# A change to a kernel

A Trainium2 kernel in Tile for eight cores. Each change is traced through the code before it is run; then its result is given, and at the end why.

## The inputs

From the reference program:

~~~python
D_MODEL = 1024
BATCH = 1
SEQ = 256
DEPTH = 1
N_MIXERS = 3
N_LAYERS_A = len(range(0, DEPTH, N_MIXERS))
N_LAYERS_B = len(range(1, DEPTH, N_MIXERS))
N_LAYERS_C = len(range(2, DEPTH, N_MIXERS))
RMS_EPS = 1e-6
N_MOD = 6
FFN_HIDDEN = -(-8 * D_MODEL // (3 * 256)) * 256
NSA_HEAD_DIM = 64
NSA_HEADS = D_MODEL // NSA_HEAD_DIM
NSA_KV_GROUPS = 4
NSA_HEADS_PER_GROUP = NSA_HEADS // NSA_KV_GROUPS
CMP_LEN = 32
CMP_STRIDE = 16
CMP_HIDDEN = 2 * NSA_HEAD_DIM
SEL_LEN = 64
SEL_TOPK = 16
WINDOW = 512
NSA_Q_BLOCK = SEL_LEN
NSA_SCALE = NSA_HEAD_DIM ** -0.5
SEL_BIG = 1e9
NSA_IN = NSA_HEADS * NSA_HEAD_DIM + 6 * NSA_KV_GROUPS * NSA_HEAD_DIM + 3 * NSA_HEADS
RWKV_HEAD_DIM = 64
RWKV_HEADS = D_MODEL // RWKV_HEAD_DIM
DECAY_LORA = 64
AAA_LORA = 64
GATE_LORA = 128
RWKV_GN_EPS = 64e-5
POOL_WINDOWS = (2, 4, 8, 16)
POOL_GROUPS = len(POOL_WINDOWS)
POOL_GROUP_DIM = D_MODEL // POOL_GROUPS
kernel_name = "hybrid_nsa_rwkv7_pool_adaln_trunk"
~~~

The reference program's inputs, by name, type and shape, before any split over the cores:

~~~text
x: bfloat16 [1, 256, 1024]
c: bfloat16 [1, 1024]
ada_w: bfloat16 [1, 1024, 6144]
ada_b: bfloat16 [1, 6144]
norm_mix_w: bfloat16 [1, 1024]
norm_ffn_w: bfloat16 [1, 1024]
ffn_w_gate: bfloat16 [1, 1024, 2816]
ffn_w_up: bfloat16 [1, 1024, 2816]
ffn_w_down: bfloat16 [1, 2816, 1024]
nsa_w_in: bfloat16 [1, 1024, 2608]
nsa_cmp_pos: bfloat16 [1, 2, 32, 64]
nsa_cmp_w1: bfloat16 [1, 2, 2048, 128]
nsa_cmp_w2: bfloat16 [1, 2, 128, 64]
nsa_qk_norm: bfloat16 [1, 4, 64]
nsa_w_out: bfloat16 [1, 1024, 1024]
rwkv_mu: bfloat16 [0, 6, 1024]
rwkv_w_rkv: bfloat16 [0, 3, 1024, 1024]
rwkv_w0: bfloat16 [0, 1024]
rwkv_wd_a: bfloat16 [0, 1024, 64]
rwkv_wd_b: bfloat16 [0, 64, 1024]
rwkv_a0: bfloat16 [0, 1024]
rwkv_wa_a: bfloat16 [0, 1024, 64]
rwkv_wa_b: bfloat16 [0, 64, 1024]
rwkv_wg_a: bfloat16 [0, 1024, 128]
rwkv_wg_b: bfloat16 [0, 128, 1024]
rwkv_k_k: bfloat16 [0, 1024]
rwkv_k_a: bfloat16 [0, 1024]
rwkv_r_k: bfloat16 [0, 16, 64]
rwkv_ln_w: bfloat16 [0, 1024]
rwkv_ln_b: bfloat16 [0, 1024]
rwkv_w_out: bfloat16 [0, 1024, 1024]
pool_w: bfloat16 [0, 4, 256, 256]
pool_b: bfloat16 [0, 1024]
pool_scale: bfloat16 [0, 1024]
~~~

## The kernel

This version passes the check below.

~~~python
import numpy as np
import concourse.bass as bass
from concourse import mybir
BF = mybir.dt.bfloat16
F32 = mybir.dt.float32
FH = mybir.dt.float16
AF = mybir.ActivationFunctionType
OP = mybir.AluOpType
AX = mybir.AxisListType
G8 = [list(range(8))]
ALL = ("core_a", "core_b", "hbm")
NEG = -1.0e30
def input_shard_spec():
    return {
        "x": (None, ALL, None),
        "c": (None, ALL),
        "ada_w": (None, ALL, None),
        "norm_ffn_w": (None, ALL),
        "ffn_w_gate": (None, None, ALL),
        "ffn_w_up": (None, None, ALL),
        "ffn_w_down": (None, ALL, None),
        "nsa_cmp_w1": (None, "hbm", None, None),
        "nsa_cmp_pos": (None, "hbm", None, None),
        "nsa_w_out": (None, None, ALL),
    }
def kernel(tc, ins, outs):
    nc = tc.nc
    act = nc.scalar.activation
    acopy = nc.scalar.copy
    V = nc.vector
    P = nc.gpsimd
    mm = nc.tensor.matmul
    SYNC = mybir.DependencyInfo(mybir.DependencyClass.Sync, mybir.DependencyReason.DATA)
    slopes_np = np.array([[2.0 ** (-8.0 * (2 * r + h + 1) / 16.0) for h in range(2)] for r in range(8)], np.float32)
    slopes_d = nc.inline_tensor(slopes_np, name="alibi_slopes")
    with (
        tc.sbuf_pool(name="sb", bufs=1) as sb,
        tc.psum_pool(name="ps", bufs=7) as ps,
        tc.psum_pool(name="pw", bufs=1) as pwp,
        nc.allow_non_contiguous_dma(reason="weight slices"),
        nc.allow_low_precision(reason="bf16 operands"),
        tc.manual_schedule(),
    ):
        def T(shape, dt, name):
            return sb.tile(shape, dt, name=name)
        def PS(shape, dt=F32, name="p"):
            return ps.tile(shape, dt, name=name, tag="ps")
        def hold(dma, on):
            tc.add_manual_dep(dma.ins, on.ins.name, SYNC, reason="queue order")
        xna = [T([128, 8, 128], FH, "xna%d" % i) for i in range(2)]
        xta = T([128, 8, 32], BF, "xta")
        m_all = T([128, 8, 16], F32, "m_all")
        hall = T([128, 8, 16], BF, "hall")
        oall = [T([128, 8, 128], BF, "oall%d" % t) for t in range(2)]
        m2a = T([128, 8, 4], F32, "m2a")
        xs2 = [T([128, 8, 128 + t], BF, "xs2_%d" % t) for t in range(2)]
        ssa = [T([8, 128], F32, "ssa%d" % t) for t in range(2)]
        ya = [T([128, 8, 128], BF, "ya%d" % t) for t in range(2)]
        za = [T([128, 8, 128], BF, "za%d" % t) for t in range(2)]
        landing = xna + [xta, m_all, hall, m2a] + oall + xs2 + ssa + ya + za
        x_sb = T([32, 1024], BF, "x_sb")
        nc.sync.dma_start(out=x_sb[:], in_=ins["x"][0])
        nc.scalar.preload_act_table_set("natural_log_exp_and_others")
        ada_m = T([128, 2048], BF, "ada_m")
        nc.sync.dma_start(out=ada_m[:], in_=ins["ada_w"][0][:, 0:2048])
        c_sb = T([128, 1], BF, "c_sb")
        nc.scalar.dma_start(out=c_sb[:], in_=ins["c"][0].rearrange("(p o) -> p o", o=1))
        rows = T([56, 128], BF, "rows")
        nc.scalar.dma_start(out=rows[0:48, :], in_=ins["ada_b"][0].rearrange("(a b) -> a b", b=128))
        nc.scalar.dma_start(out=rows[48:56, :], in_=ins["norm_mix_w"][0].rearrange("(a b) -> a b", b=128))
        pid = nc.sync.partition_id()
        g64 = (pid // 2) * 64
        w_in = ins["nsa_w_in"][0].rearrange("(k p) c -> p k c", p=128)
        wc = T([128, 8, 64], BF, "wc")
        nc.sync.dma_start(out=wc[:], in_=w_in[:, :, bass.ds(g64 + (pid % 2) * 256 + 1024, 64)])
        wq = T([128, 8, 128], BF, "wq")
        for i in range(2):
            nc.sync.dma_start(out=wq[:, 4 * i:4 * i + 4, :], in_=w_in[:, 4 * i:4 * i + 4, bass.ds(pid * 128, 128)])
        slp = T([128, 2], F32, "slp")
        nc.sync.dma_start(out=slp[:], in_=slopes_d[bass.ds(pid, 1), :].broadcast_to([128, 2]))
        rowq = T([4, 128], BF, "rowq")
        V.memset(rowq[:], 0.0)
        qkn = ins["nsa_qk_norm"][0]
        pos8 = T([8, 256], BF, "pos8")
        ident = T([128, 128], BF, "ident")
        P.memset(ident[:], 1.0)
        P.affine_select(out=ident[:], in_=ident[:], compare_op=OP.is_equal, fill=0.0, base=0,
                        pattern=[[-1, 128]], channel_multiplier=1)
        jj = T([128, 256], F32, "jj")
        P.iota(jj[:], pattern=[[1, 256]], base=0, channel_multiplier=0, allow_small_or_imprecise_dtypes=True)
        jc = T([128, 16], F32, "jc")
        P.iota(jc[:], pattern=[[16, 16]], base=31, channel_multiplier=0, allow_small_or_imprecise_dtypes=True)
        identh = T([128, 128], FH, "identh")
        P.tensor_copy(identh[:], ident[:])
        wz = T([128, 512], BF, "wz")
        V.memset(wz[:], 0.0)
        om = T([128, 1], BF, "om")
        V.memset(om[:], 1.0 / 1024)
        ones8 = T([8, 128], F32, "ones8")
        V.memset(ones8[:], 1.0)
        eps = T([128, 1], F32, "eps")
        V.memset(eps[:], 1e-6)
        bd64 = T([128, 128], BF, "bd64")
        V.memset(bd64[:], 0.0)
        V.memset(bd64[0:64, 0:64], 1.0 / 64)
        V.memset(bd64[64:128, 64:128], 1.0 / 64)
        prc = T([128, 2, 2, 64], FH, "prc")
        V.memset(prc[:], 0.0)
        hvv = T([128, 192], BF, "hvv")
        V.memset(hvv[:], 0.0)
        hid = T([128, 16], BF, "hid")
        V.memset(hid[:], 0.0)
        pidv = nc.vector.partition_id()
        g2v = (pidv // 2) * 2
        wps = pwp.tile([128, 512], F32, name="wps")
        def warm(n, w=128):
            for _ in range(n):
                mm(wps[:, 0:w], lhsT=wz[:, 0:128], rhs=wz[:, 0:w], start=True, stop=True)
        with tc.collective(replica_groups=G8, shared_outs=[t[:] for t in landing], sems=len(landing)) as cc:
            sems = list(cc.sems)
            def gather(dst, src, **pat):
                sem = sems.pop()
                inc = cc.remote_dma_broadcast_einops(dst, src, remote_sem=sem, **pat)
                cc.wait_inc(sem, inc, acquire=[dst])
            warm(19)
            ss = T([32, 2], F32, "ss")
            xjk = T([32, 2, 512], BF, "xjk")
            V.tensor_tensor_reduce(out=xjk[:, 0, :], in0=x_sb[:, 0:512], in1=x_sb[:, 0:512], op0=OP.mult, op1=OP.add,
                                   scale=1.0 / 1024, scalar=1e-6, accum_out=ss[:, 0:1])
            act(xjk[:, 1, :], x_sb[:, 512:1024], AF.Square, scale=1.0 / 32, accum_out=ss[:, 1:2])
            ce = T([128, 1], F32, "ce")
            V.tensor_scalar(ce[:], c_sb[:], -80.0, None, op0=OP.max)
            rt = T([32, 1], F32, "rt")
            act(rt[:], ss[:, 1:2], AF.Ln, bias=ss[:, 0:1])
            act(rt[:], rt[:], AF.Exp, scale=-0.5)
            act(ce[:], ce[:], AF.Exp, scale=-1.0)
            warm(10)
            dg = T([32, 32], FH, "dg")
            V.tensor_scalar(dg[:], identh[0:32, 0:32], rt[:], None, op0=OP.mult)
            V.tensor_scalar(ce[:], ce[:], 1.0, None, op0=OP.add)
            V.reciprocal(ce[:], ce[:])
            cact = T([128, 1], BF, "cact")
            V.tensor_tensor(cact[:], ce[:], c_sb[:], OP.mult)
            pxn = PS([128, 2, 4, 32], F32, "pxn")
            for k in range(8):
                mm(pxn[:, k // 4, k % 4, :], lhsT=x_sb[:, k * 128:(k + 1) * 128], rhs=dg[:], start=True, stop=True)
            prow = PS([128, 64], BF, "prow")
            nc.tensor.transpose(prow[:, 0:56], rows[:], ident[0:56, 0:56])
            pm = PS([128, 16], F32, "pm")
            for j in range(16):
                mm(pm[:, j:j + 1], lhsT=ada_m[:, j * 128:(j + 1) * 128], rhs=cact[:], start=True, stop=True)
            cols = T([128, 56], F32, "cols")
            xn_own = T([128, 2, 128], FH, "xn_own")
            xn_op = V.tensor_copy(xn_own[:], pxn[:].rearrange("p a k f -> p a (k f)"))
            V.tensor_copy(cols[:], prow[:, 0:56])
            nmw = cols[:, 48:56]
            m_own = T([128, 16], F32, "m_own")
            V.scalar_tensor_tensor(m_own[:], cols[:, 0:16], 0.125, pm[:], op0=OP.mult, op1=OP.add)
            gather(m_all[:], m_own[:], repeat="R p f -> S p R f")
            for i in range(2):
                gather(xna[i][:], xn_own[:, i, :], repeat="R p f -> S p R f")
            bj = T([128, 2, 256], F32, "bj")
            bias0 = T([128, 2, 128], F32, "bias0")
            biasc = T([128, 2, 2, 16], F32, "biasc")
            warm(24)
            wk = T([128, 8, 128], BF, "wk")
            for i in range(2):
                d = nc.sync.dma_start(out=wk[:, :, 64 * i:64 * i + 64], in_=w_in[:, :, bass.ds(g64 + (1536 + 512 * i), 64)])
                hold(d, xn_op)
            nc.sync.dma_start(out=rowq[0:2, :].rearrange("p (a d) -> p a d", a=2),
                              in_=qkn[0:2, :].unsqueeze(1).broadcast_to([2, 2, 64]))
            nc.sync.dma_start(out=rowq[2:3, :], in_=qkn[2:4, :].rearrange("a d -> (a d)").unsqueeze(0))
            nc.sync.dma_start(out=pos8[:], in_=ins["nsa_cmp_pos"][0, 0].rearrange("(i a) d -> i (a d)", a=4))
            w1 = T([128, 8, 2, 128], BF, "w1")
            w_1 = ins["nsa_cmp_w1"][0, 0].rearrange("(lg p e) m -> p lg e m", p=128, e=2)
            for i in range(2):
                nc.sync.dma_start(out=w1[:, 4 * i:4 * i + 4, :, :], in_=w_1[:, 4 * i:4 * i + 4, :, :])
            wv = T([128, 8, 176], BF, "wv")
            nc.sync.dma_start(out=wv[:, :, 128:176], in_=w_in[:, :, 2560:2608])
            for i in range(2):
                nc.sync.dma_start(out=wv[:, :, 64 * i:64 * i + 64], in_=w_in[:, :, bass.ds(g64 + (1792 + 512 * i), 64)])
            w2 = T([128, 2, 64], BF, "w2")
            nc.sync.dma_start(out=w2[:], in_=ins["nsa_cmp_w2"][0].rearrange("a p d -> p a d"))
            nfw = T([128, 1], BF, "nfw")
            nc.sync.dma_start(out=nfw[:], in_=ins["norm_ffn_w"][0].rearrange("(p o) -> p o", o=1))
            xs = T([128, 8, 256], FH, "xs")
            mod = T([128, 16], F32, "mod")
            s1 = T([128, 8], F32, "s1")
            def xmod(k, eng):
                i = xna[k // 4][:, :, 32 * (k % 4):32 * (k % 4) + 32]
                o = xs[:, k, :].rearrange("p (r f) -> p r f", r=8)
                if eng is None:
                    act(o, i, AF.Identity, scale=s1[:, k:k + 1], bias=mod[:, k:k + 1])
                else:
                    eng.tensor_scalar(o, i, s1[:, k:k + 1], mod[:, k:k + 1], op0=OP.mult, op1=OP.add)
            wcd = T([128, 8, 2, 32], BF, "wcd")
            V.tensor_copy(wcd[:], wc[:].rearrange("p k (d e) -> p k e d", e=2))
            V.tensor_reduce(mod[:], m_all[:].rearrange("p r f -> p f r"), axis=AX.X, op=OP.add)
            V.scalar_tensor_tensor(s1[:], mod[:, 8:16], 1.0, nmw, op0=OP.add, op1=OP.mult)
            for k, eng in ((0, V), (1, None), (2, P), (3, V), (4, V), (5, None), (6, P), (7, V)):
                xmod(k, eng)
            KO = (0, 3, 1, 2, 4, 7, 5, 6)
            for h in range(2):
                P.tensor_scalar(bj[:, h, :], jj[:], slp[:, h:h + 1], None, op0=OP.mult)
            for h in range(2):
                P.affine_select(out=bias0[:, h, :], in_=bj[:, h, 0:128], compare_op=OP.is_ge, fill=NEG, base=0,
                                pattern=[[-1, 128]], channel_multiplier=1)
                P.affine_select(out=bj[:, h, 128:256], in_=bj[:, h, 128:256], compare_op=OP.is_ge, fill=NEG, base=0,
                                pattern=[[-1, 128]], channel_multiplier=1)
            P.memset(biasc[:, 1, :, 15:16], NEG)
            for h in range(2):
                for t in range(2):
                    n = 15 + (t == 0)
                    P.tensor_scalar(biasc[:, t, h, 0:n], jc[:, 0:n], slp[:, h:h + 1], None, op0=OP.mult)
                    P.affine_select(out=biasc[:, t, h, 0:n], in_=biasc[:, t, h, 0:n], compare_op=OP.is_ge, fill=NEG,
                                    base=128 * t - 31, pattern=[[-16, n]], channel_multiplier=1)
            pc = PS([64, 256], F32, "pc")
            pp = [PS([128, 256], F32, "pp%d" % i) for i in range(2)]
            def mq(i, n):
                k = KO[n]
                mm(pp[i][:], lhsT=(wk if i else wq)[:, k, :], rhs=xs[:, k, :], start=(n == 0), stop=(n == 7))
            for n, k in enumerate(KO):
                mm(pc[:], lhsT=wcd[:, k, :, :].rearrange("p e d -> p (e d)"), rhs=xs[:, k, :], start=(n == 0), stop=(n == 7))
            for n in range(8):
                mq(0, n)
            X = [T([128, 64], BF, "X%d" % e) for e in range(2)]
            for a in range(4):
                for e in range(2):
                    V.tensor_copy(X[e][32 * a:32 * a + 32, :], pc[32 * e:32 * e + 32, a:256:4])
            sqs = [T([128, 256], BF, "sq%d" % i) for i in range(2)]
            rs = [T([128, 256], F32, "r%d" % i) for i in range(2)]
            pns = {}
            def square(i):
                act(sqs[i][:], pp[i][:], AF.Square)
            def mean(i):
                pns[i] = PS([128, 256], F32, "pn%d" % i)
                mm(pns[i][:], lhsT=bd64[:], rhs=sqs[i][:], start=True, stop=True)
            def lnr(i):
                act(rs[i][:], pns[i][:], AF.Ln, bias=eps[:])
            def expr(i):
                act(rs[i][:], rs[i][:], AF.Exp, scale=-0.5)
            qn = T([128, 256], FH, "qn")
            qx = T([128, 256], FH, "qx")
            kn = T([128, 256], FH, "kn")
            ppos = PS([128, 2, 8], BF, "ppos")
            for e in range(2):
                nc.tensor.transpose(ppos[:, e, :], pos8[:].rearrange("p (a e) -> p a e", e=2)[:, :, e], ident[0:8, 0:8])
            prq = PS([128, 4], BF, "prq")
            nc.tensor.transpose(prq[:], rowq[:], ident[0:4, 0:4])
            square(0)
            posT = T([128, 2, 8], BF, "posT")
            acopy(posT[:], ppos[:])
            qkw = T([128, 4], F32, "qkw")
            acopy(qkw[:], prq[:])
            qw8 = T([128, 1], F32, "qw8")
            V.tensor_scalar(qw8[:], qkw[:, 0:1], 0.125, None, op0=OP.mult)
            for n in range(4):
                mq(1, n)
            mean(0)
            lnr(0)
            for n in range(4, 8):
                mq(1, n)
            square(1)
            expr(0)
            ph = PS([128, 16], F32, "ph")
            def phid(lgs):
                for lg in lgs:
                    for e in range(2):
                        mm(ph[:, 0:15], lhsT=w1[:, lg, e, :], rhs=posT[:, e, lg:lg + 1].broadcast_to([128, 15]),
                           start=(lg == 0 and e == 0), stop=False)
                        mm(ph[:, 0:15], lhsT=w1[:, lg, e, :], rhs=X[e][:, lg:lg + 57:4], start=False,
                           stop=(lg == 7 and e == 1))
            phid(range(0, 4))
            mean(1)
            phid(range(4, 8))
            lnr(1)
            V.scalar_tensor_tensor(qn[:], pp[0][:], qw8[:], rs[0][:], op0=OP.mult, op1=OP.mult)
            V.tensor_copy(qx[0:64, :], qn[64:128, :])
            V.tensor_copy(qx[64:128, :], qn[0:64, :])
            hv = T([128, 15], F32, "hv")
            V.tensor_scalar(hv[:], ph[:, 0:15], -9.0, None, op0=OP.max)
            h2 = T([128, 15], F32, "h2")
            V.tensor_tensor(h2[:], hv[:], hv[:], OP.mult)
            V.scalar_tensor_tensor(h2[:], h2[:], 1.0 / 0.044715, hv[:], op0=OP.add, op1=OP.mult)
            expr(1)
            act(h2[:], h2[:], AF.Exp, scale=-1.5957691216057308 * 0.044715)
            V.scalar_tensor_tensor(kn[:], pp[1][:], qkw[:, 2:3], rs[1][:], op0=OP.mult, op1=OP.mult)
            hid_near = V.tensor_scalar(h2[:], h2[:], 1.0, None, op0=OP.add)
            V.reciprocal(h2[:], h2[:])
            hid_op = V.tensor_tensor(hid[:, 0:15], h2[:], hv[:], OP.mult)
            gather(hall[:], hid[:], repeat="R p f -> S p R f")
            ada_f = T([128, 4096], BF, "ada_f")
            for i in range(2):
                d = nc.sync.dma_start(out=ada_f[:, i * 2048:(i + 1) * 2048],
                                      in_=ins["ada_w"][0][:, 2048 + i * 2048:4096 + i * 2048])
                if i == 1:
                    hold(d, hid_near)
            wo = T([128, 8, 128], BF, "wo")
            nc.sync.dma_start(out=wo[:], in_=ins["nsa_w_out"][0].rearrange("(k p) m -> p k m", p=128))
            wg = T([128, 8, 352], BF, "wg")
            wu = T([128, 8, 352], BF, "wu")
            wd = T([128, 3, 1024], BF, "wd")
            def load_gu(w, nm, i):
                return nc.sync.dma_start(out=w[:, 4 * i:4 * i + 4, :],
                                         in_=ins[nm][0][512 * i:512 * i + 512, :].rearrange("(k p) m -> p k m", p=128))
            load_gu(wg, "ffn_w_gate", 0)
            load_gu(wu, "ffn_w_up", 0)
            load_gu(wg, "ffn_w_gate", 1)
            nmx = T([128, 2, 2, 2], F32, "nmx")
            sums = T([128, 2, 2, 2], F32, "sums")
            cf = T([128, 2, 2, 2], F32, "cf")
            sneg = [T([128, 2, 2, 128 * (t + 1)], F32, "sn%d" % t) for t in range(2)]
            pr = [T([128, 2, 2, 128 * (t + 1)], FH, "pr%d" % t) for t in range(2)]
            ptk = T([128, 2, 4, 256], FH, "ptk")
            ptc = T([128, 2, 128], FH, "ptc")
            bias = [bias0, bj]
            def sc_mm(t):
                nk = 128 * (t + 1)
                qs = slice(t * 128, t * 128 + 128)
                scs = []
                for b in range(2):
                    bs = slice(64 * b, 64 * b + 64)
                    sc = PS([128, 2, nk], F32, "sc%d%d" % (t, b))
                    for h in range(2):
                        mm(sc[:, h, :], lhsT=(qn if h == b else qx)[bs, qs], rhs=kn[bs, 0:nk], start=True, stop=True)
                    scs.append(sc)
                return scs
            def soft(t, scs, b, hs=(0, 1)):
                for h in hs:
                    V.tensor_tensor_reduce(out=sneg[t][:, h, b, :], in0=scs[b][:, h, :], in1=bias[t][:, h, :], op0=OP.add,
                                           op1=OP.min, scale=-1.0, scalar=-0.5 * NEG,
                                           accum_out=nmx[:, t, b, h:h + 1])
            def expo(t, b, h):
                act(pr[t][:, h, b, :], sneg[t][:, h, b, :], AF.Exp, scale=-1.0, bias=nmx[:, t, b, h:h + 1],
                    accum_out=sums[:, t, b, h:h + 1])
            def coef(t):
                cv = cf[:, t, :, :]
                V.scalar_tensor_tensor(cv, sums[:, t, :, :], 1e-30, eg[:, t, 1:3, :], op0=OP.max, op1=OP.mult)
                return lambda: V.reciprocal(cv, cv)
            def scale(t, b, h):
                V.tensor_scalar(pr[t][:, h, b, :], pr[t][:, h, b, :], cf[:, t, b, h:h + 1], None, op0=OP.mult)
            pts = {}
            def trans(t, b):
                for h in range(2):
                    for kt in range(t + 1):
                        if b == 0 and h == 0:
                            pts[t, kt] = PS([128, 4, 128], FH, "pt%d%d" % (t, kt))
                        nc.tensor.transpose(pts[t, kt][:, 2 * h + b, :], pr[t][:, h, b, kt * 128:(kt + 1) * 128], identh[:])
            def trans_out(t, kt):
                (acopy if kt else V.tensor_copy)(ptk[:, kt, :, t * 128:(t + 1) * 128], pts[t, kt][:])
            def trans_c():
                ptp = PS([128, 2, 128], FH, "ptp")
                for t in range(2):
                    nc.tensor.transpose(ptp[:, t, :], prc[:, t, :, :].rearrange("p h n -> p (h n)"), identh[:])
                V.tensor_copy(ptc[:], ptp[:])
            def pv_out(t, vc):
                qs = slice(t * 128, t * 128 + 128)
                po = PS([128, 128], F32, "po%d" % t)
                for h in range(2):
                    hs = slice(64 * h, 64 * h + 64)
                    first = True
                    for kt in range(t + 1):
                        for b in range(2):
                            vs = slice(64 * b, 64 * b + 64)
                            mm(po[hs, :], lhsT=vv[:, kt, vs], rhs=ptk[:, kt, 2 * h + b, qs], start=first, stop=False)
                            first = False
                    mm(po[hs, :], lhsT=vc[:, h, :], rhs=ptc[:, t, :], start=False, stop=True)
                ot = T([128, 128], BF, "ot%d" % t)
                o = V.tensor_copy(ot[:], po[:])
                if t == 0:
                    hold(load_gu(wu, "ffn_w_up", 1), o)
                gather(oall[t][:], ot[:], repeat="R p f -> S p R f")
            vv = T([128, 2, 128], BF, "vv")
            eg = T([128, 2, 3, 2], F32, "eg")
            pvs = {}
            def values(t):
                pvs[t] = PS([128, 176], F32, "pv%d" % t)
                for k in range(8):
                    mm(pvs[t][:], lhsT=xs[:, k, t * 128:(t + 1) * 128], rhs=wv[:, k, :], start=(k == 0), stop=(k == 7))
            def gates_out(t):
                V.tensor_scalar(eg[:, t, :, :],
                                pvs[t][:, 128:176].rearrange("p (b h) -> p b h", b=3)[:, :, bass.ds(pidv * 2, 2)],
                                -80.0, None, op0=OP.max)
            def values_out(t):
                acopy(vv[:, t, :], pvs[t][:, 0:128])
            warm(8, 256)
            sc1 = sc_mm(1)
            sc0 = sc_mm(0)
            values(1)
            soft(1, sc1, 0)
            hk = T([128, 16], BF, "hk")
            V.tensor_copy(hk[:], hall[:, bass.ds(g2v, 1), :].rearrange("p o f -> p (o f)"))
            expo(1, 0, 0)
            expo(1, 0, 1)
            soft(1, sc1, 1, (0,))
            pkc = PS([64, 16], F32, "pkc")
            mm(pkc[:], lhsT=w2[:, 0, :], rhs=hk[:], start=True, stop=True)
            sqc = T([64, 16], BF, "sqc")
            kcs = T([64, 16], F32, "kcs")
            V.tensor_copy(kcs[:], pkc[:])
            V.tensor_copy(hvv[:, 64:80], hall[:, bass.ds(g2v + 1, 1), :].rearrange("p o f -> p (o f)"))
            V.tensor_tensor(sqc[:], kcs[:], kcs[:], OP.mult)
            soft(1, sc1, 1, (1,))
            pnc = PS([64, 16], F32, "pnc")
            mm(pnc[:], lhsT=bd64[0:64, 0:64], rhs=sqc[:], start=True, stop=True)
            values(0)
            expo(1, 1, 0)
            rc = T([64, 16], F32, "rc")
            act(rc[:], pnc[:], AF.Ln, bias=eps[0:64, :])
            gates_out(1)
            act(eg[:, 1, :, :], eg[:, 1, :, :], AF.Exp, scale=-1.0)
            act(rc[:], rc[:], AF.Exp, scale=-0.5)
            expo(1, 1, 1)
            values_out(1)
            soft(0, sc0, 0)
            V.tensor_scalar(eg[:, 1, :, :], eg[:, 1, :, :], 1.0, None, op0=OP.add)
            kcn = T([64, 16], FH, "kcn")
            V.scalar_tensor_tensor(kcn[:], kcs[:], qkw[0:64, 1:2], rc[:], op0=OP.mult, op1=OP.mult)
            soft(0, sc0, 1)
            gates_out(0)
            act(eg[:, 0, :, :], eg[:, 0, :, :], AF.Exp, scale=-1.0)
            scc = PS([128, 2, 2, 16], F32, "scc")
            for t in range(2):
                for h in range(2):
                    mm(scc[:, t, h, :], lhsT=(qx if h else qn)[0:64, t * 128:t * 128 + 128], rhs=kcn[:], start=True, stop=True)
            warm(5, 256)
            snc = T([128, 2, 2, 16], F32, "snc")
            mxc = T([128, 2, 2], F32, "mxc")
            smc = T([128, 2, 2], F32, "smc")
            inv1 = coef(1)
            V.tensor_tensor(snc[:], scc[:], biasc[:], OP.add)
            inv1()
            V.tensor_reduce(mxc[:], snc[:], axis=AX.X, op=OP.max)
            scale(1, 0, 0)
            V.scalar_tensor_tensor(snc[:], mxc[:].unsqueeze(3).broadcast_to([128, 2, 2, 16]), 0.5 * NEG, snc[:],
                                   op0=OP.max, op1=OP.subtract)
            expo(0, 0, 0)
            act(snc[:], snc[:], AF.Exp, scale=-1.0)
            expo(0, 0, 1)
            expo(0, 1, 0)
            scale(1, 0, 1)
            scale(1, 1, 0)
            scale(1, 1, 1)
            trans(1, 0)
            trans(1, 1)
            V.tensor_scalar(eg[:, 0, :, :], eg[:, 0, :, :], 1.0, None, op0=OP.add)
            V.tensor_reduce(smc[:], snc[:], axis=AX.X, op=OP.add)
            V.scalar_tensor_tensor(smc[:], smc[:], 1e-30, eg[:, :, 0, :], op0=OP.max, op1=OP.mult)
            pm2 = PS([128, 32], F32, "pm2")
            for j in range(32):
                mm(pm2[:, j:j + 1], lhsT=ada_f[:, j * 128:(j + 1) * 128], rhs=cact[:], start=True, stop=True)
            pvc = PS([128, 2, 64], F32, "pvc")
            for h in range(2):
                mm(pvc[:, h, :], lhsT=hvv[:, 64 - 64 * h:192 - 64 * h], rhs=w2[:, 1, :], start=True, stop=True)
            trans_out(1, 0)
            trans_out(1, 1)
            V.reciprocal(smc[:], smc[:])
            vc = T([128, 2, 64], BF, "vc")
            acopy(vc[:], pvc[:])
            values_out(0)
            expo(0, 1, 1)
            V.tensor_tensor(prc[:, :, :, 0:16], snc[:], smc[:].unsqueeze(3).broadcast_to([128, 2, 2, 16]), OP.mult)
            m2o = T([128, 8, 4], F32, "m2o")
            V.scalar_tensor_tensor(m2o[:].rearrange("p s j -> p j s"),
                                   cols[:, 16:48].rearrange("p (j s) -> p j s", j=4), 0.125,
                                   pm2[:].rearrange("p (j s) -> p j s", j=4), op0=OP.mult, op1=OP.add)
            gather(m2a[:], m2o[:], rearrange="R p S f -> S p R f")
            inv0 = coef(0)
            trans_c()
            inv0()
            scale(0, 0, 0)
            scale(0, 0, 1)
            pv_out(1, vc)
            scale(0, 1, 0)
            scale(0, 1, 1)
            trans(0, 0)
            trans(0, 1)
            pxt = PS([128, 8, 32], BF, "pxt")
            for k in range(8):
                nc.tensor.transpose(pxt[:, k, :], x_sb[:, k * 128:(k + 1) * 128], ident[0:32, 0:32])
            xt32 = T([128, 8, 32], BF, "xt32")
            acopy(xt32[:], pxt[:])
            gather(xta[:], xt32[:], rearrange="R p S f -> S p R f")
            xt_own = xta[:].rearrange("p r f -> p (r f)")
            trans_out(0, 0)
            xpre = T([128, 256], F32, "xpre")
            dgf = T([128, 128], BF, "dgf")
            xo = [T([128, 128 + t], BF, "xo%d" % t) for t in range(2)]
            pv_out(0, vc)
            m2 = T([128, 4], F32, "m2")
            V.tensor_reduce(m2[:], m2a[:].rearrange("p r f -> p f r"), axis=AX.X, op=OP.add)
            s2 = T([128, 1], F32, "s2")
            V.scalar_tensor_tensor(s2[:], m2[:, 2:3], 1.0, nfw[:], op0=OP.add, op1=OP.mult)
            gs = T([128, 1], F32, "gs")
            V.tensor_tensor(gs[:], m2[:, 0:1], s2[:], OP.mult)
            V.tensor_scalar(xpre[:], xt_own, s2[:], None, op0=OP.mult)
            acopy(xo[1][:, 128:129], m2[:, 1:2])
            x1b = T([128, 256], BF, "x1b")
            x1q = [T([128, 128], BF, "x1q%d" % t) for t in range(2)]
            def outproj(t):
                qs = slice(t * 128, t * 128 + 128)
                py = PS([128, 128], F32, "py%d" % t)
                for k in range(8):
                    mm(py[:], lhsT=wo[:, k, :], rhs=oall[t][:, k, :], start=(k == 0), stop=(k == 7))
                o = V.scalar_tensor_tensor(xo[t][:, 0:128], py[:], gs[:], xpre[:, qs], op0=OP.mult, op1=OP.add)
                gather(xs2[t][:], xo[t][:], repeat="R p f -> S p R f")
                V.scalar_tensor_tensor(x1b[:, qs], py[:], m2[:, 0:1], xt_own[:, qs], op0=OP.mult, op1=OP.add)
                act(x1q[t][:], x1b[:, qs], AF.Square)
            def sumsq(t):
                pss = PS([1, 128], F32, "pss%d" % t)
                mm(pss[:], lhsT=om[:], rhs=x1q[t][:], start=True, stop=True)
                ssr = T([1, 128], F32, "ssr%d" % t)
                o = acopy(ssr[:], pss[:])
                if t == 0:
                    d = nc.sync.dma_start(out=wd[:, 0:2, :],
                                          in_=ins["ffn_w_down"][0][0:256, :].rearrange("(j p) m -> p j m", p=128))
                    hold(d, o)
                    nc.sync.dma_start(out=wd[0:96, 2, :], in_=ins["ffn_w_down"][0][256:352, :])
                gather(ssa[t][:], ssr[:], repeat="R p f -> S (R p) f")
            NJ = (128, 128, 96)
            pgu = {}
            r2s = {}
            bgus = {}
            ats = [T([128, 3, 128], BF, "at%d" % t) for t in range(2)]
            xin = {1: xs2[1]}
            def gu(t, j, ks):
                if (t, j) not in pgu:
                    pgu[t, j] = PS([128, 2, 128 + t], F32, "pg%d%d" % (t, j))
                for i, w in enumerate((wg, wu)):
                    for k in ks:
                        mm(pgu[t, j][0:NJ[j], i, :], lhsT=w[:, k, j * 128:j * 128 + NJ[j]], rhs=xin[t][:, k, :],
                           start=(i == 0 and k == 0), stop=(i == 1 and k == 7))
            def rstd2(t):
                pr2 = pwp.tile([128, 512], F32, name="wps")
                mm(pr2[:, 0:128], lhsT=ones8[:], rhs=ssa[t][:], start=True, stop=True)
                l2 = T([128, 128], F32, "l2_%d" % t)
                act(l2[:], pr2[:, 0:128], AF.Ln, bias=eps[:])
                r2 = T([128, 128], F32, "r2_%d" % t)
                act(r2[:], l2[:], AF.Exp, scale=-0.5)
                r2s[t] = r2
            def ffn_act(t, j):
                n = NJ[j]
                pg = pgu[t, j]
                if t == 1:
                    bgus[j] = T([128, 2], F32, "bgu%d" % j)
                    V.tensor_copy(bgus[j][0:n, :], pg[0:n, :, 128])
                bgu = bgus[j]
                tt = T([128, 2, 128], F32, "tt%d%d" % (t, j))
                V.tensor_tensor(tt[0:n, :, :], pg[0:n, :, 0:128],
                                r2s[t][0:n, :].unsqueeze(1).broadcast_to([n, 2, 128]), OP.mult)
                e1 = T([128, 128], F32, "e1_%d%d" % (t, j))
                act(e1[0:n, :], tt[0:n, 0, :], AF.Silu, bias=bgu[0:n, 0:1])
                return lambda: V.scalar_tensor_tensor(ats[t][0:n, j, :], tt[0:n, 1, :], bgu[0:n, 1:2], e1[0:n, :],
                                                      op0=OP.add, op1=OP.mult)
            yp = [T([128, 8, 128], BF, "yp%d" % t) for t in range(2)]
            def down(t, m, on_act):
                pd = PS([128, 2, 128], F32, "pd%d%d" % (t, m))
                for mi in range(2):
                    c0 = (2 * m + mi) * 128
                    for j in range(3):
                        mm(pd[:, mi, :], lhsT=wd[0:NJ[j], j, c0:c0 + 128], rhs=ats[t][0:NJ[j], j, :], start=(j == 0),
                           stop=(j == 2))
                (acopy if on_act else V.tensor_copy)(yp[t][:, 2 * m:2 * m + 2, :], pd[:])
            H0, H1 = range(0, 4), range(4, 8)
            outproj(1)
            sumsq(1)
            outproj(0)
            gu(1, 0, H0)
            sumsq(0)
            gu(1, 1, H0)
            gu(1, 2, H0)
            rstd2(1)
            gu(1, 0, H1)
            rstd2(0)
            nc.scalar.preload_act_table(AF.Silu)
            gu(1, 1, H1)
            gu(1, 2, H1)
            V.tensor_scalar(dgf[:], ident[:], m2[:, 3:4], None, op0=OP.mult)
            xin[0] = xs2[0]
            for j in range(3):
                gu(0, j, range(8))
            f = [ffn_act(1, j) for j in range(3)]
            for j in range(3):
                f[j]()
            f = [ffn_act(0, 0), ffn_act(0, 1)]
            f[0]()
            f.append(ffn_act(0, 2))
            f[1]()
            f[2]()
            for m in range(4):
                down(1, m, m % 2 == 0)
            gather(ya[1][:], yp[1][:], rearrange="R p S f -> S p R f")
            for m in range(4):
                down(0, m, m % 2 == 0)
            gather(ya[0][:], yp[0][:], rearrange="R p S f -> S p R f")
            for t in (1, 0):
                qs = slice(t * 128, t * 128 + 128)
                pz = PS([128, 128], F32, "pz%d" % t)
                mm(pz[:], lhsT=x1b[:, qs], rhs=ident[:], start=True, stop=False)
                for r in range(8):
                    mm(pz[:], lhsT=ya[t][:, r, :], rhs=dgf[:], start=False, stop=(r == 7))
                zo = T([128, 128], BF, "zo%d" % t)
                V.tensor_copy(zo[:], pz[:])
                gather(za[t][:], zo[:], repeat="R p f -> S p R f")
                nc.sync.dma_start(out=outs[0][0][qs, :], in_=za[t][:].rearrange("p r f -> p (r f)"))
~~~

## The check

Each version is built for the chip and then run in the instruction-level simulator with its race detector on. The run must end, and the outputs must be finite and agree with the reference within bounds. A version can fail by a data race, a semaphore race, a deadlock, NaN or inf, wrong values, a read of memory that it has not written, or a refusal by the build. The simulator fills memory that was never written with NaN and refuses most reads of bytes that still belong to an earlier tile. Tile gives a tile its slot at its first write; tiles of one tag take their slots in the order in which the code first writes them, while other ready work may be reordered; a deadlock over slots is found when the kernel is built.

## Change 1, to the kernel above

~~~diff
--- before.py
+++ after.py
@@ -412,6 +412,7 @@
             act(rc[:], rc[:], AF.Exp, scale=-0.5)
             expo(1, 1, 1)
             values_out(1)
+            values_out(0)
             soft(0, sc0, 0)
             V.tensor_scalar(eg[:, 1, :, :], eg[:, 1, :, :], 1.0, None, op0=OP.add)
             kcn = T([64, 16], FH, "kcn")
@@ -446,35 +447,30 @@
             V.tensor_scalar(eg[:, 0, :, :], eg[:, 0, :, :], 1.0, None, op0=OP.add)
             V.tensor_reduce(smc[:], snc[:], axis=AX.X, op=OP.add)
             V.scalar_tensor_tensor(smc[:], smc[:], 1e-30, eg[:, :, 0, :], op0=OP.max, op1=OP.mult)
+            pvc = PS([128, 2, 64], F32, "pvc")
+            for h in range(2):
+                mm(pvc[:, h, :], lhsT=hvv[:, 64 - 64 * h:192 - 64 * h], rhs=w2[:, 1, :], start=True, stop=True)
             pm2 = PS([128, 32], F32, "pm2")
             for j in range(32):
                 mm(pm2[:, j:j + 1], lhsT=ada_f[:, j * 128:(j + 1) * 128], rhs=cact[:], start=True, stop=True)
-            pvc = PS([128, 2, 64], F32, "pvc")
-            for h in range(2):
-                mm(pvc[:, h, :], lhsT=hvv[:, 64 - 64 * h:192 - 64 * h], rhs=w2[:, 1, :], start=True, stop=True)
+            warm(2, 256)
             trans_out(1, 0)
             trans_out(1, 1)
             V.reciprocal(smc[:], smc[:])
             vc = T([128, 2, 64], BF, "vc")
             acopy(vc[:], pvc[:])
-            values_out(0)
             expo(0, 1, 1)
             V.tensor_tensor(prc[:, :, :, 0:16], snc[:], smc[:].unsqueeze(3).broadcast_to([128, 2, 2, 16]), OP.mult)
             m2o = T([128, 8, 4], F32, "m2o")
             V.scalar_tensor_tensor(m2o[:].rearrange("p s j -> p j s"),
                                    cols[:, 16:48].rearrange("p (j s) -> p j s", j=4), 0.125,
                                    pm2[:].rearrange("p (j s) -> p j s", j=4), op0=OP.mult, op1=OP.add)
+            trans_c()
+            inv0 = coef(0)
             gather(m2a[:], m2o[:], rearrange="R p S f -> S p R f")
-            inv0 = coef(0)
-            trans_c()
             inv0()
             scale(0, 0, 0)
             scale(0, 0, 1)
-            pv_out(1, vc)
-            scale(0, 1, 0)
-            scale(0, 1, 1)
-            trans(0, 0)
-            trans(0, 1)
             pxt = PS([128, 8, 32], BF, "pxt")
             for k in range(8):
                 nc.tensor.transpose(pxt[:, k, :], x_sb[:, k * 128:(k + 1) * 128], ident[0:32, 0:32])
@@ -482,18 +478,26 @@
             acopy(xt32[:], pxt[:])
             gather(xta[:], xt32[:], rearrange="R p S f -> S p R f")
             xt_own = xta[:].rearrange("p r f -> p (r f)")
+            pv_out(1, vc)
+            scale(0, 1, 0)
+            scale(0, 1, 1)
+            trans(0, 0)
+            trans(0, 1)
+            warm(3, 256)
+            m2 = T([128, 4], F32, "m2")
+            V.tensor_reduce(m2[:], m2a[:].rearrange("p r f -> p f r"), axis=AX.X, op=OP.add)
             trans_out(0, 0)
-            xpre = T([128, 256], F32, "xpre")
+            s2 = T([128, 1], F32, "s2")
+            V.scalar_tensor_tensor(s2[:], m2[:, 2:3], 1.0, nfw[:], op0=OP.add, op1=OP.mult)
             dgf = T([128, 128], BF, "dgf")
             xo = [T([128, 128 + t], BF, "xo%d" % t) for t in range(2)]
             pv_out(0, vc)
-            m2 = T([128, 4], F32, "m2")
-            V.tensor_reduce(m2[:], m2a[:].rearrange("p r f -> p f r"), axis=AX.X, op=OP.add)
-            s2 = T([128, 1], F32, "s2")
-            V.scalar_tensor_tensor(s2[:], m2[:, 2:3], 1.0, nfw[:], op0=OP.add, op1=OP.mult)
+            warm(6, 256)
             gs = T([128, 1], F32, "gs")
             V.tensor_tensor(gs[:], m2[:, 0:1], s2[:], OP.mult)
+            xpre = T([128, 256], F32, "xpre")
             V.tensor_scalar(xpre[:], xt_own, s2[:], None, op0=OP.mult)
+            V.tensor_scalar(dgf[:], ident[:], m2[:, 3:4], None, op0=OP.mult)
             acopy(xo[1][:, 128:129], m2[:, 1:2])
             x1b = T([128, 256], BF, "x1b")
             x1q = [T([128, 128], BF, "x1q%d" % t) for t in range(2)]
@@ -531,7 +535,7 @@
                         mm(pgu[t, j][0:NJ[j], i, :], lhsT=w[:, k, j * 128:j * 128 + NJ[j]], rhs=xin[t][:, k, :],
                            start=(i == 0 and k == 0), stop=(i == 1 and k == 7))
             def rstd2(t):
-                pr2 = pwp.tile([128, 512], F32, name="wps")
+                pr2 = PS([128, 128], F32, "pr2_%d" % t)
                 mm(pr2[:, 0:128], lhsT=ones8[:], rhs=ssa[t][:], start=True, stop=True)
                 l2 = T([128, 128], F32, "l2_%d" % t)
                 act(l2[:], pr2[:, 0:128], AF.Ln, bias=eps[:])
@@ -563,10 +567,12 @@
                 (acopy if on_act else V.tensor_copy)(yp[t][:, 2 * m:2 * m + 2, :], pd[:])
             H0, H1 = range(0, 4), range(4, 8)
             outproj(1)
+            warm(4, 256)
             sumsq(1)
             outproj(0)
+            warm(3, 256)
+            sumsq(0)
             gu(1, 0, H0)
-            sumsq(0)
             gu(1, 1, H0)
             gu(1, 2, H0)
             rstd2(1)
@@ -575,7 +581,6 @@
             nc.scalar.preload_act_table(AF.Silu)
             gu(1, 1, H1)
             gu(1, 2, H1)
-            V.tensor_scalar(dgf[:], ident[:], m2[:, 3:4], None, op0=OP.mult)
             xin[0] = xs2[0]
             for j in range(3):
                 gu(0, j, range(8))
@@ -596,6 +601,7 @@
             for t in (1, 0):
                 qs = slice(t * 128, t * 128 + 128)
                 pz = PS([128, 128], F32, "pz%d" % t)
+                warm(4, 256)
                 mm(pz[:], lhsT=x1b[:, qs], rhs=ident[:], start=True, stop=False)
                 for r in range(8):
                     mm(pz[:], lhsT=ya[t][:, r, :], rhs=dgf[:], start=False, stop=(r == 7))
~~~

### Trace

1. The hunks in order.
 - `values_out(0)` moves up, directly after `values_out(1)` (ACT read of the `pv0` bank, write of `vv[:,0,:]`).
 - The `pvc` matmuls go before `pm2` (tag "ps"), and `warm(2, 256)` follows.
 - `trans_c()` and `coef(0)` change places, both ahead of the `m2a` gather.
 - The `pxt` transposes, `xt32` copy and `xta` gather go before `pv_out(1)`.
 - `m2` and `s2` move around `trans_out(0, 0)`; `xpre` moves down; the `dgf` write moves up; warms are added.
 - `pr2` leaves the `wps` pool for tag "ps".
 - `sumsq(0)` goes before `gu(1, 0, H0)`, and warms are added, the last before each `pz`.

2. `values_out(0)`: is `pv0` complete? `values(0)` precedes `expo(1, 1, 0)` in the code, and its tile is eighth after `sc10, sc11, sc00, sc01, pv1, pkc, pnc`. `sc10` is freed by `soft(1, sc1, 0)` on VectorE, which needs nothing from `pv0`. The ACT copy thus waits only on earlier matmuls.

3. Do ACT and VectorE now meet in one bank? `gates_out(0)` reads `pvs[0][:, 128:176]` and `values_out(0)` reads columns 0:128. The Trainium skill's PSUM page says two engines reading one bank and quadrant collide. Both name the same tile, and Tile serializes two engines on one bank within a tensor, so the VectorE read follows the ACT read. ACT does not need `gates_out(0)` before its own copy, so no cycle arises. `vv[:,0,:]` is read first in `pv_out(1)`, later than the copy.

4. `pvc` first: `hvv[:, 64:80]` is written by VectorE before `soft(1, sc1, 1, (1,))`, and `w2` is loaded long before. At `pm2` the live "ps" tiles are `pt10, pt11, pvc, pm2`: four of seven. The reader of `pvc` is `acopy(vc...)`, and of `pm2` the `m2o` operation, both ahead of any later dependent matmul.

5. `trans_c()` before `coef(0)`: the transposes need `prc`, written on VectorE just before `m2o`. The `ptc` copy waits on TensorE, which waits on `prc`, `ada_f` and the warms, none of them behind `coef(0)`. `sums[:,0]` has all four columns by `expo(0, 1, 1)`, and `eg[:,0]` already had its +1. `inv0` still follows `coef(0)`.

6. Gathers: is a semaphore used differently? `sems.pop()` now gives `xta` an earlier index than `oall[1]`. Every core runs the same code, each gather owns one semaphore, and the sixteen landing tiles still meet sixteen calls. `xt32` needs `x_sb` and `ident` only. No rank's send waits on a later step of another rank.

7. Slots after that: `ptp, pxt, po1, pt00, po0`; each is read by a copy that comes before the next few allocations, so at most a few live at once. `m2` now makes VectorE wait for `m2a` before `trans_out(0, 0)`; every rank's `m2o` is earlier on its VectorE, so this wait ends.

8. Names and first writes: `s2` reads `m2[:, 2:3]` and `nfw`; `gs`, `xpre`, `dgf` follow `m2`; `xpre` follows the `xta` gather. `dgf` is read first by the `pz` loop, and the deleted later write was the same expression. `outproj` reads `gs` and `xpre` after both writes.

9. `pr2` in tag "ps". Sequence: `py1, pss1, py0, pss0, pg10, pg11, pg12, pr2_1, pr2_0, pg00, pg01, pg02`. Does it run out of slots? Before `pr2_1` the tiles with readers still to come are `pg10, pg11, pg12`; `pr2_1` makes four and dies at its `Ln`. At `pg02` the live set is six `pg` tiles. Even if `pg02` took the slot of `pg10` by rotation, `ffn_act(1, 0)` needs only `pg10` and `r2s[1]`, finished by earlier matmuls, so TensorE would merely wait. The `pd` tiles follow the `ffn_act` reads.

10. `sumsq(0)` earlier: TensorE waits for `x1q[0]` from ACT, which waits for VectorE on `py0`, all before `gu`. The `hold` on `wd` names the `ssr` copy, unchanged.

11. Warms write `wps[:, 0:256]` from the 512-column `wz`. With `pr2` gone from that pool, `wps` has no successor, so the late warms before `pz` touch bytes still its own. By the skill, a start flag clears bits only in its own bank, so the `pg` and `pz` groups keep theirs; all writers are TensorE. Banks remain 7 + 1 = 8.

12. Weighing: no fault was found. The riskiest new access is the early ACT read of `pv0` beside `gates_out(0)`, closed by the tile-level bank ordering; next is `pr2` in the shared tag, closed by the count of six. The forecast is a pass.

Verdict before the run: it passes the check (chance of passing: 91 in 100).

### Result

The version passed the check.

## Why change 1 passed

A near version deadlocked:

~~~text
concourse.bass_interp.DeadlockException: Deadlock detected!
Tile wps_808 (needed by I-809, InstMatmult from kernel.py::539) is waiting for a slot of tag 'wps' (without tag= or offset=, a tile's tag is its name) of pool 'pw' (bufs=1); all of that tag's slots are held by wps_172.
If the tiles on a line above must be live at the same time, raise bufs= for their tag or give some of them another tag.
Core 0, ins I-811, InstActivation from kernel.py::541 deadlocked waiting for instruction I-809, InstMatmult from kernel.py::539 to complete in instruction I-811
[cut]
~~~

From that version to this one:

~~~diff
--- before.py
+++ after.py
@@ -536,5 +536,5 @@
                            start=(i == 0 and k == 0), stop=(i == 1 and k == 7))
             def rstd2(t):
-                pr2 = pwp.tile([128, 512], F32, name="wps")
+                pr2 = PS([128, 128], F32, "pr2_%d" % t)
                 mm(pr2[:, 0:128], lhsT=ones8[:], rhs=ssa[t][:], start=True, stop=True)
                 l2 = T([128, 128], F32, "l2_%d" % t)
~~~

The place most easily broken is the lifetime of `wps`. `def warm` always writes the one tile first written by `warm(19)`, and the change puts `warm(4, 256)` in the last loop, ahead of each `pz`. That is the only added warm after `rstd2(1)` and `rstd2(0)`, so `wps` stays live past both.

In the near version `rstd2` still allocated `pr2 = pwp.tile([128, 512], F32, name="wps")` from a pool with `bufs=1`. Its message says `wps_808`, needed by I-809, waits for the slot held by `wps_172`, and that I-811, an activation, waits for I-809. These fit the `ones8` matmul and the `Ln`. Likely cycle (the message does not name the holder's last user): the slot is freed only after the `pz` warms, which come later in TensorE's order than I-809 and behind work that needs `r2`.

`pr2 = PS([128, 128], F32, "pr2_%d" % t)` removes the second claimant. Tag "ps" has seven slots; at `pr2_1` only `pg10`, `pg11` and `pg12` still have readers to come, and at `pg02` six `pg` tiles do. The rule, that with `bufs=1` a tag's only slot stays taken until the holder's last access, comes from the message and the code. The kernel before the change was protected because its last warm, `warm(5, 256)`, preceded `rstd2`.

The trace in hindsight. Step 11 decided it: `wps` "has no successor", so the late warms keep their own bytes; step 9 supplied the slot count. Step 12 ranked the `pv0` read above this, though the near run shows the pool choice to be where the build breaks.

Step 6 is false in "gives `xta` an earlier index than `oall[1]`". `sems.pop()` takes from the end: of sixteen, indices 15 to 11 go to `m_all`, the two `xna`, `hall` and `m2a`, then `xta` takes 10 and `oall[1]` takes 9. The order is still the same on every core.

The pass settles the moved gathers and copies in the simulator only; step 3's bank ordering on a chip is not run.

To carry over. When a change adds a use of a long-lived tile, as `warm` before `pz` does here, find every other tile of its tag in a `bufs=1` pool that is first written between the long-lived tile's first write and that last use, and check that the last use does not have to wait behind that first write, by a dependency or, as here, by the engine order that `tc.manual_schedule()` fixes.
